# A change to a kernel

A Trainium2 kernel in raw Bass. Each change is traced through the code before it is run; then its result is given, and at the end why.

## The inputs

From the reference program:

~~~python
D_MODEL = 1024
BATCH = 1
SEQ = 512
DEPTH = 1
D_MIX = D_MODEL
D_A = D_MIX // 2
D_B = D_MIX - D_A
CHUNK = 128
H_A = 4
HD_A = D_A // H_A
H_B = 4
HD_B = D_B // H_B
CONV_W = 31
D_FF = 4 * D_MODEL
IN_COLS = 2 * D_A + 2 * D_B
EPS = 1e-6
HEAD_DIM = 64
DSA_HEADS = 8
DIFF_HEADS = 4
DIFF_DIM = 64
IDX_HEADS = 8
IDX_DIM = 64
TOPK_MAX = 256
D_FF_2 = 4 * D_MODEL
ROPE_THETA = 10000.0
Q_BLOCK = 128
NEG = -1e30
DSA_W = DSA_HEADS * HEAD_DIM
DIFF_W = DIFF_HEADS * 2 * DIFF_DIM
MIX_W = DSA_W + DIFF_W
IN_SIZES = (DSA_W, DSA_W, DSA_W,
            IDX_HEADS * IDX_DIM, IDX_DIM, IDX_HEADS,
            DIFF_W, DIFF_W, DIFF_W)
IN_COLS_2 = int(sum(IN_SIZES))
SPLIT_POINTS = tuple(int(v) for v in np.cumsum(IN_SIZES)[:-1])
f32 = jnp.float32
_drawn_inputs = setup_inputs
def setup_inputs(seed=0):
    out = dict(first_inputs(seed))
    for name, value in second_inputs(seed + 1).items():
        if name != "x":
            out[name + "_2"] = value
    return out
def setup_inputs(seed=0):
    import zlib
    import numpy as np
    out = dict(_drawn_inputs(seed))
    spreads = {}
    factors = {'sgu_ln_g': 9.54,
     'sgu_ln_b': 23.607,
     'conv_ln_b': 3.391,
     'g_post_mix_2': 3.989,
     'g_pre_mlp_2': 12.617,
     'g_post_mlp_2': 45.136,
     'g_diff_sub_2': 12.129,
     'lambda_q1_2': 43.528,
     'lambda_k1_2': 200.0,
     'lambda_q2_2': 2.781,
     'sgu_b': 3.059}
    for name, (base, spread) in spreads.items():
        noise = np.random.default_rng([zlib.crc32(name.encode()), seed]).standard_normal(out[name].shape)
        drawn = base * np.exp(spread * noise) if base else spread * noise
        out[name] = __import__('jax').numpy.asarray(drawn.astype(out[name].dtype))
    for name, factor in factors.items():
        out[name] = (out[name] * factor).astype(out[name].dtype)
    return out
~~~

## The kernel

This version passes the check below. Parts that the changes do not touch are left out, as marked.

~~~python
from contextlib import ExitStack
import math
import numpy as np
import concourse.bass as bass
from concourse import mybir
F32 = mybir.dt.float32
F32R = mybir.dt.float32r
ALU = mybir.AluOpType
ACT = mybir.ActivationFunctionType
P = 128
D = 1024
S = 512
KT = D // P
TB = S // P
FF = 4 * D
FT = FF // P
FH = FT // 2
# ... lines 18 to 43 left out
C_IDXK = C_FF1 + 4 * FH
C_QI = C_IDXK + 1
# ... lines 46 to 51 left out
C_FF2 = C_OUT2 + 8
# ... lines 53 to 55 left out
E_P2 = E_FF1 + 2 * FH
E_VD = E_P2 + 13
# ... lines 58 to 67 left out
PIECES = {19: 1, 20: 1, 21: 1, 27: 2, 30: 2, 31: 2, 32: 2}
# ... lines 69 to 79 left out
def pieces_at(n):
    if n < min(PIECES):
        return range(0)
    first = sum(PIECES.get(m, 3) for m in range(min(PIECES), n))
    return range(first, first + PIECES.get(n, 3))
# ... lines 85 to 89 left out
def rope_tokens(g):
    return LATER if g < 2 else slice(0, S)
# ... lines 92 to 100 left out
for _name, _n in (("norm1", 8), ("norm2", 8), ("final", 8), ("pre_mix", 8), ("post_mix", 8),
                  ("pre_mlp", 8), ("conv_b", 4), ("conv_g", 4), ("conv_lb", 4),
# ... lines 103 to 105 left out
NCOLS = _at
ROW_BS, ROW_LAM = 0, S
NROWS = S + 4 * HD
# ... lines 109 to 116 stand in the diff
def run_of(p):
    return next(run for run in range(len(PAIR_RUNS)) if p in pairs_of(run))
def place_in(p):
# ... lines 120 to 124 left out
def slot_of(p, role):
    first, _, count = PAIR_RUNS[run_of(p)]
    return (first + 2 * count + role) % SLOTS
def free_at(p, role):
    first = PAIR_RUNS[run_of(p)][0]
    return first - SLOTS + (slot_of(p, role) - first) % SLOTS + 1
def evacuations(f):
    return E_FF1 + f if f < 2 * FH else E_FF2 + f - 2 * FH
def square_bank(p):
    return 3 if p in (pairs_of(2)[-1], pairs_of(3)[-1]) else 5
def build(nc, a):
    ctx = ExitStack()
    with ctx:
# ... lines 138 to 146 left out
        def sem(name):
            return ctx.enter_context(nc.semaphore(name))
# ... lines 149 to 184 left out
        tmp = [sb(f"tmp{i}", [P, S]) for i in range(4)]
# ... lines 186 to 217 left out
        ropey = at("ropey", [P, 2, 2, S], F32, ul_at + 16384)
        probs4 = at("probs4", [P, 4, S], F32, ul_at + 24576)
        ym = at("ym", [P, KT, S], F32, uh_at + 8192)
        y0, y1 = x[:, 0:TB], x[:, TB:2 * TB]
        x4_rows = nc.dram_tensor("x4_rows", (TB, P, D), F32, kind="Internal").ap()
        post = at("post", [P, D], F32, behind + 8192)
# ... lines 224 to 236 left out
        cosr = at("cosr", [P, S], F32, behind + 10240)
        sinr = at("sinr", [P, S], F32, behind + 12288)
# ... lines 239 to 246 left out
        bank = [ctx.enter_context(nc.psum_tensor(f"bank{i}", [P, S], F32)) for i in range(8)]
# ... lines 248 to 265 left out
        high_ready, split_ready, chunk_done = sem("high_ready"), sem("split_ready"), sem("chunk_done")
# ... lines 267 to 269 left out
        sums_done, totals_ready, sd_ready, rn_ready, bc_done, bc_used = (
            sem("sums_done"), sem("totals_ready"), sem("sd_ready"), sem("rn_ready"), sem("bc_done"), sem("bc_used"))
        xh_ready, xl_ready, sq_ready, sq_added = sem("xh_ready"), sem("xl_ready"), sem("sq_ready"), sem("sq_added")
        x1_ready, part_done, conv_pool = sem("x1_ready"), sem("part_done"), sem("conv_pool")
        x1_kept, tap_ready, first_even_done = sem("x1_kept"), sem("tap_ready"), sem("first_even_done")
        evacuated, down_out = sem("evacuated"), sem("down_out")
# ... lines 276 to 288 left out
        scaled_part, t_made, t_rounded, t_ready = (
            sem("scaled_part"), sem("t_made"), sem("t_rounded"), sem("t_ready"))
        sum_made, sum_rounded, sum_ready = sem("sum_made"), sem("sum_rounded"), sem("sum_ready")
        product_done, product_kept, part_added = sem("product_done"), sem("product_kept"), sem("part_added")
        raised, row_scaled = sem("raised"), sem("row_scaled")
        natural_done, even_out_done = sem("natural_done"), sem("even_out_done")
# ... lines 295 to 300 stand in the diff
        logit_done, relu_out, score_step, top_step = (
            sem("logit_done"), sem("relu_out"), sem("score_step"), sem("top_step"))
# ... lines 303 to 313 left out
        first_squares, first_bias, first_gained, last_squares, last_root, last_factor, last_gained, first_scaled = (
            sem("first_squares"), sem("first_bias"), sem("first_gained"), sem("last_squares"), sem("last_root"),
            sem("last_factor"), sem("last_gained"), sem("first_scaled"))
# ... lines 317 to 324 left out
        def product_bank(p, i):
            return bank[(7 * place_in(p) + i + FIRST_BANK[run_of(p)]) % 5][:, EARLY]
# ... lines 327 to 332 left out
        def by_token(ap):
            return ap.rearrange("p (n half) -> p half n", half=2)
        def two(ap):
            return ap.rearrange("p (half n) -> p half n", half=2)
        def quarters(ap, i):
            return two(ap)[:, :, P * i:P * i + P]
        block = ctx.enter_context(nc.Block())
        @block.sync
        def _(sp):
            stream = a["wstream"]
            for k in range(KT):
                if k == 0:
                    sp.dma_start(raw[0][:, 0:512], stream[0][:, 0:512]).then_inc(half_loaded, 16)
                sp.dma_start(x[:, k], a["xT"][k]).then_inc(x_loaded[k], 16)
                if k == 3:
                    sp.dma_start(raw[0][:, 512:], stream[0][:, 512:]).then_inc(raw_loaded[0], 16)
            for c in (1, 2, 3):
                sp.dma_start(raw[c][:], stream[c]).then_inc(raw_loaded[c], 16)
            def load_rounds(first, last):
                with sp.Fori(first, last) as i:
                    for c in range(SLOTS):
                        sp.wait_ge(split_ready, i * SLOTS + (c - SLOTS + 1))
                        sp.dma_start(raw[c][:], stream[bass.ds(i * SLOTS + c, 1), :, :].rearrange("a p n -> (a p) n")
                                     ).then_inc(raw_loaded[c], 16)
            def load(n):
# ... lines 358 to 364 stand in the diff
                    for part in range(2):
                        p0 = 64 * (hh % 2) + 32 * part
                        sp.dma_start(dst[p0:p0 + 32, 2 * m + hh // 2], ropey[32 * hh:32 * hh + 32, g % 2, part]
                                     ).then_inc(rope_moved[g % 2], 16)
            moving = (C_OUT2 - 1) // SLOTS
            def load_range(first, last):
                middle = -(-first // SLOTS)
                for n in range(first, middle * SLOTS):
# ... lines 373 to 376 left out
            def load_behind_pairs(run):
                first, last = chunk_of(pairs_of(run)[0]), chunk_of(pairs_of(run)[-1]) + 2
                for n in range(first + SLOTS, last + SLOTS):
                    sp.wait_ge(sum_made, 4 * (pairs_of(run)[0] + (n - SLOTS - first) // 2 + 1))
# ... lines 381 to 383 left out
            load_range(C_FF1 + FH + SLOTS, C_FF1 + 2 * FH + SLOTS)
            load_behind_pairs(1)
            load_range(C_FF1 + 3 * FH + SLOTS, moving * SLOTS)
# ... lines 387 to 391 left out
            load_range((moving + 3) * SLOTS, C_FF2 + PLAIN + SLOTS)
# ... lines 393 to 396 left out
            def store(t, d):
                ds = slice(512 * d, 512 * d + 512)
                sp.dma_start(a["out"][t][:, ds], x4rows[:, t, ds]).then_inc(stored, 16)
            for t in range(TB):
                if t:
                    sp.wait_ge(pool_result, t)
                    store(t - 1, 0)
                sp.wait_ge(result, t + 1)
                store(t, 1)
            sp.wait_ge(result, TB + 1)
            store(TB - 1, 0)
            sp.wait_ge(stored, 16 * 2 * TB)
        @block.gpsimd
        def _(pool):
# ... lines 411 to 431 left out
            for i in range(4):
# ... lines 433 to 440 left out
                nc.gpsimd.tensor_tensor(wl[0][:, quarter], raw[0][:, quarter], wh[0][:, quarter].bitcast(F32),
                                        ALU.subtract).then_inc(half_split if i < 3 else split_ready, 1)
# ... lines 443 to 590 left out
        def _(pe):
# ... lines 592 to 837 left out
            def out1_last(o):
# ... lines 839 to 844 left out
                if o >= 4:
                    pe.wait_ge(xl_ready, KT + o - 3)
# ... lines 847 to 879 left out
            def feed_first(c0, e0, xl0, i, squares, between=None):
# ... lines 881 to 884 left out
                pe.wait_ge(xl_ready, xl0 + KT)
# ... lines 886 to 895 left out
            def pair(p):
                n, run = chunk_of(p), run_of(p)
                e = evacuations(tile_pair(p))
                alone = place_in(p) == 0
# ... lines 900 to 902 left out
                if alone:
                    pe.wait_ge(evacuated, e - 2)
                    if run == 3:
                        pe.wait_ge(down_out, 16 + TB + 1)
                else:
                    pe.wait_ge(part_added, 5 * p - 3)
                product(out[0], slot[0], 0, lambda k: xh[:, k, EARLY], lambda k: xl[:, k, EARLY]
                        ).then_inc(product_done, 1)
                if alone:
                    if run in (0, 2):
                        pe.wait_ge(t_ready, 16 if run else 6)
                    if run == 3:
                        pe.wait_ge(down_out, 16 + TB + 2)
                else:
                    pe.wait_ge(part_added, 5 * p - 2)
                product(out[1], slot[0], 1, lambda k: xh[:, 4 + k, EARLY], lambda k: xl[:, 4 + k, EARLY]
                        ).then_inc(product_done, 1)
                if run == 3 and alone:
# ... lines 921 to 926 stand in the diff
                else:
                    pe.wait_ge(part_added, 5 * p)
                product(out[2], slot[1], 1, lambda k: t_high[1][:, k], lambda k: t_low[1][:, k]
                        ).then_inc(product_done, 1)
                pe.wait_ge(sum_ready, 4 * p + 2)
                pe.wait_ge(evacuated, e if alone else e - 1)
                product(out[3], slot[1], 0, lambda k: t_high[0][:, k], lambda k: t_low[0][:, k]
# ... lines 934 to 941 stand in the diff
                        ).then_inc(product_done, 1)
                pe.wait_ge(sum_ready, 4 * p + 4)
# ... lines 944 to 947 left out
                pe.wait_ge(part_added, 5 * p + 1)
                product(out[6], slot[3], 0, lambda k: t_high[3][:, k], lambda k: t_low[3][:, k]
                        ).then_inc(chunk_done, 2)
            def spread_kept():
                pe.wait_ge(sum_ready, 4 * len(pairs_of(0)))
                norm_spread(5)
# ... lines 954 to 963 stand in the diff
                    pe.wait_ge(split_ready, dn0 + c + 1)
                    if kk == 0 and h:
                        pe.wait_ge(down_out, 8 * h + o - 1)
                    chunk_transposed((dn0 + c) % SLOTS, bank[4 + o][:], uh, ul, tiles0=8 * kk,
                                     operand=(ul_ready, h * FH + 8 * kk) if o == 0 else None,
                                     start=kk == 0, stop=kk == 1, hooks={0: spread_kept} if c == h == 0 else {})
                with pe.Fori(1, 4) as r:
                    for c in range(4):
                        o, kk = divmod(c, 2)
                        pe.wait_ge(split_ready, r * 4 + (dn0 + c + 1))
                        if kk == 0:
                            pe.wait_ge(down_out, r * 2 + (8 * h + o - 1))
# ... lines 976 to 980 left out
            def project(n, u, operand=None, hooks={}, tokens=slice(0, S)):
                pe.wait_ge(split_ready, n + 1)
                if n == C_QI + 3:
                    pe.wait_ge(down_out, 16)
                else:
                    pe.wait_ge(evacuated, E_P2 + u - 3)
                out = bank[5] if n == C_QI + 3 else bank[u % 4]
                chunk_transposed(n % SLOTS, out[:, tokens], xh, xl, operand=operand, hooks=hooks, tokens=tokens)
            def logits(i0):
                for i in range(i0, i0 + 4):
                    tb, h = 1 + i // HEADS, i % HEADS
                    N = (tb + 1) * P
                    if i in (0, 4):
                        pe.wait_ge(rope_moved[i // 4], 16 * 8)
                    if i == 0:
                        pe.wait_ge(ki_moved, 64)
                        pe.wait_ge(down_out, 16)
                        pe.wait_ge(wnat_ready, 1)
                        pe.wait_ge(evacuated, E_P2 + 5)
                        pe.wait_ge(bc_used, 8)
# ... lines 1001 to 1009 left out
            pe.wait_ge(bc_used, 7)
# ... lines 1011 to 1014 left out
            pe.wait_ge(evacuated, E_P2 + 1)
# ... lines 1016 to 1059 left out
            def values(n):
# ... lines 1061 to 1068 left out
                else:
# ... lines 1070 to 1072 left out
                    elif tb == 0:
                        pe.wait_ge(xl_ready, 3 * KT + 4 + h - 1)
# ... lines 1075 to 1085 left out
            def out2_part(o, k, slot, out):
                pe.wait_ge(xl_ready, 3 * KT + (k + 4) % 8 + 1)
                ws = slice(k % 4 * 256 + o % 2 * P, k % 4 * 256 + o % 2 * P + P)
                return three(out[:], wh[slot][:, ws], wl[slot][:, ws], xh[:, k], xl[:, k], k % 4 == 0, k % 4 == 3)
            def out2_piece(piece):
                o, k = divmod(piece, 4)
                n = C_OUT2 + o // 2
                if k == 0:
# ... lines 1094 to 1097 left out
                    if o == 1:
                        pe.wait_ge(xl_ready, 3 * KT + DIFF_HEADS)
# ... lines 1100 to 1114 left out
            def step(n):
                if n + 2 < TILES:
                    scores(n + 2)
                if n in SPREAD_AT and SPREAD_AT[n] < 2:
                    h = SPREAD_AT[n]
                    pe.wait_ge(bc_used, 8 + h)
# ... lines 1121 to 1129 left out
                if n in SPREAD_AT and SPREAD_AT[n] == 2:
                    pe.wait_ge(bc_used, 10)
                    norm_spread(10)
                if n in SPREAD_AT and SPREAD_AT[n] == 3:
                    pe.wait_ge(xl_ready, 3 * KT + 3)
# ... lines 1135 to 1141 left out
            def out2(m, ks):
                n = C_OUT2 + 4 + m
                pe.wait_ge(split_ready, n + 1)
                if m == 0 and ks[0] == 0:
                    pe.wait_ge(xl_ready, 3 * KT + 4 + 3)
# ... lines 1147 to 1162 left out
            norm_sums_last(12, 5 * KT)
            norm_spread(12)
            keep_warm(WARM_MIDDLE)
# ... lines 1166 to 1172 stand in the diff
                    pe.wait_ge(split_ready, n + 1)
                    if j == 0 and d == 1:
                        pe.wait_ge(evacuated, E_FF2 + (h + 1) * FH)
                    for t in order:
# ... lines 1177 to 1192 stand in the diff
                            mm(out, uh[:, f, ts], low, start=False, stop=False)
                            last = mm(out, ul[:, f, ts], high, start=False, stop=f == 15)
                        if j == 7 and t != order[-1]:
# ... lines 1196 to 1211 left out
            for h in range(2):
                if h == 0:
                    feed_first(C_FF2, E_FF2, 4 * KT, 13, 6 * KT)
                for p in pairs_of(2 + h):
                    pair(p)
                for d in range(2):
                    rows_group(C_FF2 + 2 * FH * h + FH + 8 * d, h, d)
        @block.scalar
        def _(act):
# ... lines 1221 to 1236 left out
            def norm_rb(i, out):
                act.wait_ge(bc_done, i + 1)
                A(out[:], NB[:], ACT.Copy).then_inc(bc_used, 1)
# ... lines 1240 to 1266 left out
            def sigmoid(j):
                act.wait_ge(evacuated, 2 * j + 2)
                A(tmb[j][:], tmp[j][:], ACT.Sigmoid).then_inc(sig_ready, 1)
            def head_in(h):
                act.wait_ge(centered, h + 1)
                if h >= 2:
                    act.wait_ge(bc_used, h)
# ... lines 1274 to 1276 left out
            def head_out(h):
                act.wait_ge(bc_used, h + 2)
# ... lines 1279 to 1287 left out
            def u_gelu(j):
                act.wait_ge(evacuated, E_U + j + 1)
                A(ug[:, j], tmp[j % 2][:], ACT.Gelu).then_inc(u_ready, 1)
# ... lines 1291 to 1361 left out
            for k in range(KT):
                act.wait_ge(x1_ready, k + 1)
                A(two(xh[:, k]), by_token(x1_bank[k % 4][:]), ACT.Copy, scale=col("norm2", k)).then_inc(xh_ready, 1)
                A(two(x[:, k]), by_token(x1_bank[k % 4][:]), ACT.Copy).then_inc(x1_kept, 1)
                act.wait_ge(x1_kept, k + 1)
                square(x[:, k])
            def scaled_parts(k, gain):
                if k % 4 >= 2:
                    act.wait_ge(t_ready, 2 * k - 2)
                for b, part, columns in zip(t_banks[k], (k % 4, 4 + k % 4), (EARLY, LATE)):
                    A(b[:, EARLY], x[:, part, columns], ACT.Copy, scale=col(gain, part)).then_inc(scaled_part, 1)
            def t_round(k):
                act.wait_ge(t_made, 4 * k + 4)
                for sides, b in zip(t_sides, t_banks[k]):
                    A(sides[:, :, 0, k % 4], two(b[:]), ACT.Copy).then_inc(t_rounded, 1)
# ... lines 1377 to 1385 left out
            def keep_product(p):
                act.wait_ge(product_done, 6 * p + 1)
                if place_in(p):
                    act.wait_ge(part_added, 5 * p - 3)
                A(two(first_product(p)), by_token(product_bank(p, 0)), ACT.Copy).then_inc(product_kept, 1)
            def raise_tile(p, i):
                f = tile_pair(p) + i
                act.wait_ge(evacuated, evacuations(f) + 1)
                A(pair_buffer(p, i), pair_buffer(p, i), ACT.Relu).then_inc(raised, 1)
                act.wait_ge(raised, 2 * p + i + 1)
                A(uh[:, f % FH], pair_buffer(p, i), ACT.Square).then_inc(uh_ready, 1)
# ... lines 1397 to 1400 left out
            def plain_tiles(c0, first, norm, k0, p, gain):
                def evacuate(c):
                    act.wait_ge(chunk_done, c0 + c + 1)
                    act.wait_ge(ul_ready, first + c - 1) if c >= 2 else act.wait_ge(sq_added, 6 * KT if first else 2 * KT)
                    A(two(sq[c % 2][:]), by_token(bank[c % 4][:]), ACT.Relu).then_inc(evacuated, 1)
                def squared(c):
                    act.wait_ge(evacuated, evacuations(first + c) + 1)
                    A(uh[:, c], sq[c % 2][:], ACT.Square).then_inc(uh_ready, 1)
                    A(sq[c % 2][:], sq[c % 2][:], ACT.Square).then_inc(square_ready, 1)
                scaled_parts(k0, gain)
                if first:
                    act.wait_ge(xl_ready, 5 * KT)
                else:
                    act.wait_ge(xl_ready, 2 * KT)
                    act.wait_ge(sq_added, 2 * KT)
                scaled_parts(k0 + 1, gain)
                t_round(k0)
                evacuate(0)
                t_round(k0 + 1)
                scaled_parts(k0 + 2, gain)
                squared(0)
                evacuate(1)
                scaled_parts(k0 + 3, gain)
                t_round(k0 + 2)
                squared(1)
                evacuate(2)
                t_round(k0 + 3)
# ... lines 1428 to 1439 left out
            def pair_tiles(run):
                keep_product(pairs_of(run)[0])
                for p in pairs_of(run):
# ... lines 1443 to 1452 left out
            act.wait_ge(xl_ready, KT + 6)
# ... lines 1454 to 1458 left out
            act.wait_ge(down_out, 8)
            pair_tiles(1)
            act.wait_ge(chunk_done, C_FF1 + 3 * FH)
            act.dma_start(cosr[:], a["cos"]).then_inc(tables_loaded, 16)
            act.dma_start(sinr[:], a["sin"]).then_inc(tables_loaded, 16)
            act.wait_ge(gain_ready, 1)
            for k in range(KT):
                act.wait_ge(down_out, 8 + k + 1)
# ... lines 1467 to 1473 left out
            A(nlam[:, 2:4], nlam[:, 0:2], ACT.Exp).then_inc(lam_exp, 1)
            act.wait_ge(tables_scaled, 2)
# ... lines 1476 to 1482 stand in the diff
                        p0 = 64 * (hh % 2) + 32 * part
                        act.dma_start(dst[p0:p0 + 32, 2 * m + hh // 2, cs], ropey[32 * hh:32 * hh + 32, g % 2, part, cs]
                                      ).then_inc(rope_moved[g % 2], 16)
            act.wait_ge(ki_ready, 1)
# ... lines 1487 to 1540 left out
                    act.wait_ge(turned, turns_to(n - 1) + e + 1)
                    A(pT[n % 2][e][:, 0:N], bank[turn_bank[e]][:, 0:N], ACT.Copy).then_inc(pT_ready, 1)
            def keep_output(h):
# ... lines 1544 to 1550 stand in the diff
                act.wait_ge(o_kept, h + 1)
                A(sq[h % 2][:], kept[h][:], ACT.Square).then_inc(head_sq, 1)
            def head_roots(n):
                act.wait_ge(sums_done, n // 8 * 2 + 7)
                A(sd[:, 0:8], NB[:, 0:8], ACT.Sqrt).then_inc(sd_ready, 1)
            def head_high(h):
                act.wait_ge(chunk_done, C_OUT2)
                act.wait_ge(bc_used, 9 + h)
                A(xh[:, 4 + h], kept[h][:] if h < 2 else NB[:], ACT.Copy).then_inc(xh_ready, 1)
            def step(n):
# ... lines 1561 to 1571 left out
                for piece in pieces_at(n):
                    o, k = divmod(piece, 4)
                    if k == 3:
# ... lines 1575 to 1578 left out
                        A(two(ym[:, o]), by_token(bank[(2, 7)[o % 2]][:]), ACT.Copy).then_inc(evacuated, 1)
# ... lines 1580 to 1605 left out
            def keep_x4(k):
                act.wait_ge(xl_ready, 4 * KT + k + 1)
# ... lines 1608 to 1613 left out
            for k in range(KT):
                if k == 0:
                    act.wait_ge(x4_begun, 1)
                    A(quarters(xh[:, 0], 0), quarters(x4_bank[0][:], 0), ACT.Copy, scale=col("pre_mlp", 0)).then_inc(x4_half_high, 1)
                    act.wait_ge(x4_ready, 1)
                    A(quarters(xh[:, 0], 1), quarters(bank[3][:], 1), ACT.Copy, scale=col("pre_mlp", 0)).then_inc(xh_ready, 1)
# ... lines 1620 to 1625 stand in the diff
                    square(x[:, k - 1])
            keep_x4(KT - 1)
            act.wait_ge(x4_kept, KT)
            square(x[:, KT - 1])
            act.wait_ge(xl_ready, 4 * KT + 6)
            act.wait_ge(bc_used, 13)
            plain_tiles(C_FF2, 2 * FH, 13, 4, pairs_of(2)[0], "pre_mlp")
            pair_tiles(2)
            for k in range(KT):
                act.wait_ge(x4_turned, k + 1)
                for b in range(4):
                    act.dma_start(x4_rows.rearrange("t (c j) d -> j (t c) d", j=32)[:, :, k * P + 32 * b:k * P + 32 * b + 32],
# ... lines 1638 to 1641 left out
            act.wait_ge(chunk_done, C_FF2 + 2 * FH)
            pair_tiles(3)
            act.wait_ge(chunk_done, C_FF2 + 3 * FH)
            act.dma_start(post[:], a["post"].partition_broadcast(P)).then_inc(post_loaded, 16)
            for i in range(4):
                act.wait_ge(x4_saved[i], 16 * KT)
# ... lines 1648 to 1655 stand in the diff
                A(tmb[t][:], y1[:, t], ACT.Square, scale=row_scale[:, t:t + 1],
                  accum_out=row_squares[:, 4 + t:5 + t]).then_inc(last_squares, 1)
                act.wait_ge(last_squares, t + 1)
# ... lines 1659 to 1671 left out
        def _(dve):
            V = nc.vector
            chain = [0]
            def link(ins):
                chain[0] += 1
                ins.then_inc(dve_chain, 1)
                dve.wait_ge(dve_chain, chain[0])
            def mul(out, p, q):
                return V.tensor_tensor(out, p, q, ALU.mult)
# ... lines 1681 to 1691 left out
            def low_part(k, src, gain):
                dve.wait_ge(xh_ready, lows[0] + 1)
                V.scalar_tensor_tensor(out=two(xl[:, k]), in0=src, scalar=gain, in1=two(xh[:, k].bitcast(F32)),
                                       op0=ALU.mult, op1=ALU.subtract).then_inc(xl_ready, 1)
                lows[0] += 1
            def low_of(k, src):
                dve.wait_ge(xh_ready, lows[0] + 1)
                V.tensor_tensor(xl[:, k], src, xh[:, k].bitcast(F32), ALU.subtract).then_inc(xl_ready, 1)
                lows[0] += 1
            def lam_products():
                link(mul(tmp[0][:, 0:HD], rows[:, ROW_LAM:ROW_LAM + HD], rows[:, ROW_LAM + HD:ROW_LAM + 2 * HD]))
                V.reduce_sum(nlam[:, 0:1], tmp[0][:, 0:HD], mybir.AxisListType.X).then_inc(lam_dots, 1)
                link(mul(tmp[1][:, 0:HD], rows[:, ROW_LAM + 2 * HD:ROW_LAM + 3 * HD], rows[:, ROW_LAM + 3 * HD:]))
                V.reduce_sum(nlam[:, 1:2], tmp[1][:, 0:HD], mybir.AxisListType.X).then_inc(lam_dots, 1)
# ... lines 1706 to 1718 left out
            V.memset(tmp[0][:], 0.0).then_inc(zeros_ready, 1)
# ... lines 1720 to 1734 left out
            dve.wait_ge(bc_used, 1)
            def value(j):
                dve.wait_ge(chunk_done, C_GLU + 2 * j + 1)
                mul(two(gpad[:, j, PAD:]), by_token(bank[(2 * j) % 4][:]), two(rb[:])).then_inc(evacuated, 1)
            def gate(j):
                dve.wait_ge(chunk_done, C_GLU + 2 * j + 2)
                mul(two(tmp[j][:]), by_token(bank[(2 * j + 1) % 4][:]), two(rb[:])).then_inc(evacuated, 1)
            def glu(j):
                dve.wait_ge(sig_ready, j + 1)
                mul(gpad[:, j, PAD:], gpad[:, j, PAD:], tmb[j][:]).then_inc(glu_ready, 1)
            steps = [0]
            def conv(taps):
                for i in range(steps[0], steps[0] + taps):
# ... lines 1748 to 1763 left out
                    else:
                        out = (conv_o if t % 2 else conv_a)[:, j % 2] if t >= TAPS - 2 else acc
                        ins = V.scalar_tensor_tensor(out=out, in0=src, scalar=w, in1=acc, op0=ALU.mult, op1=ALU.add)
# ... lines 1767 to 1940 left out
            def t_sums(k, part, gain):
                first, second = x[:, k % 4], x[:, 4 + k % 4]
# ... lines 1943 to 2026 left out
            def scaled_down(k, n0, done0):
# ... lines 2028 to 2030 left out
                V.tensor_tensor(two(x[:, k]), down, two(x[:, k]), ALU.add).then_inc(down_out, 1)
            def plain_run(c0, norm, k0, p, gain):
# ... lines 2033 to 2047 left out
                dve.wait_ge(t_ready, 2 * k0 + 8)
# ... lines 2049 to 2085 left out
            dve.wait_ge(bc_used, 6)
            link(mul(rb[:], rb[:], rb[:]))
            second = pairs_of(1)[0]
# ... lines 2089 to 2099 left out
            mul(fgp[:], col("final", 0, 8), col("pre_mix", 0, 8)).then_inc(gain_ready, 1)
            dve.wait_ge(gain_ready, 1)
            for k in range(KT):
                scaled_down(k, C_FF1 + 3 * FH, 8)
                low_part(k, two(x[:, k]), fgp[:, k:k + 1])
                if k == 0:
                    dve.wait_ge(uh_ready, 2 * FH)
# ... lines 2107 to 2113 left out
            link(V.reciprocal(rn[:, 0:4], sd[:, 0:4]))
            link(mul(stats[:, 0, 0:4], rn[:, 0:4], NB[:, 4:8]))
            mul(rn[:, 4:8], stats[:, 0, 0:4], rn[:, 0:4]).then_inc(second_mean, 1)
            dve.wait_ge(sd_ready, 8)
            link(V.reciprocal(stats[:, 1, 0:4], sd[:, 4:8]))
            mul(rn1[:], stats[:, 1, 0:4], rn[:, 0:4]).then_inc(rn_ready, 2)
            dve.wait_ge(bc_done, 7)
            dve.wait_ge(tables_loaded, 32)
            mul(cosr[:], cosr[:], NB[:]).then_inc(tables_scaled, 1)
            mul(sinr[:], sinr[:], NB[:]).then_inc(tables_scaled, 1)
# ... lines 2124 to 2127 left out
            link(mul(two(tmp[0][0:32, :]), by_token(b0[0:32, :]), two(cosr[0:32, :])))
            link(mul(two(tmp[1][0:32, :]), by_token(b0[32:64, :]), two(sinr[0:32, :])))
            link(V.tensor_tensor(tmb[0][0:32, :], tmp[0][0:32, :], tmp[1][0:32, :], ALU.subtract))
            link(mul(two(tmp[0][0:32, :]), by_token(b0[32:64, :]), two(cosr[0:32, :])))
            link(mul(two(tmp[1][0:32, :]), by_token(b0[0:32, :]), two(sinr[0:32, :])))
            V.tensor_tensor(tmb[1][0:32, :], tmp[0][0:32, :], tmp[1][0:32, :], ALU.add).then_inc(ki_ready, 1)
            dve.wait_ge(bc_used, 7)
            V.scalar_tensor_tensor(out=two(tmp[3][64:96, :]), in0=by_token(b0[64:96, :]), scalar=IDX_SCALE, in1=two(rb[64:96, :]),
# ... lines 2136 to 2145 stand in the diff
            def rope_second(g, n, second):
                dve.wait_ge(chunk_done, n + 2)
                cs = rope_tokens(g)
                mul(two(tmp[1][:, cs]), by_token(second[:, cs]), two(sinr[:, cs])).then_inc(rope_step, 1)
                mul(two(tmp[2][:, cs]), by_token(second[:, cs]), two(cosr[:, cs])).then_inc(evacuated, 1)
# ... lines 2151 to 2171 stand in the diff
                    N = (tb + 1) * P
                    dve.wait_ge(relu_out, i + 1)
                    w = wnat[:, tb, h:h + 1]
# ... lines 2175 to 2177 left out
                    else:
                        dve.wait_ge(score_step, i)
                        ins = V.scalar_tensor_tensor(out=work[:, tb, 0:N], in0=relus[i % 4][:, 0:N], scalar=w,
                                                     in1=work[:, tb, 0:N], op0=ALU.mult, op1=ALU.add)
                    ins.then_inc(score_step, 1)
                    if h == HEADS - 1:
                        dve.wait_ge(score_step, i + 1)
                        link(V.tensor_tensor(work[:, tb, N - P:N], work[:, tb, N - P:N], mask[:, S - P:], ALU.add))
# ... lines 2186 to 2206 left out
            def x3_scale(k):
                if k == 0:
                    dve.wait_ge(bc_used, 8)
# ... lines 2210 to 2271 left out
            def head_low(h):
                if h == 2:
                    dve.wait_ge(xl_ready, 3 * KT + 2)
                    lows[0] += 2
                dve.wait_ge(xh_ready, lows[0] + 1)
                V.tensor_tensor(xl[:, 4 + h], NB[:], xh[:, 4 + h].bitcast(F32), ALU.subtract).then_inc(xl_ready, 1)
                lows[0] += 1
            def step(n):
# ... lines 2280 to 2302 left out
                if n in SPREAD_AT:
                    h = SPREAD_AT[n]
                    dve.wait_ge(bc_done, 9 + h)
                    V.scalar_tensor_tensor(out=kept[h][:] if h < 2 else NB[:], in0=kept[h][:], scalar=diff_gain[:],
                                           in1=NB[:], op0=ALU.mult, op1=ALU.mult).then_inc(bc_used, 1)
# ... lines 2308 to 2334 left out
            for k in range(KT):
# ... lines 2336 to 2339 left out
                if k < KT - 1:
                    V.tensor_tensor(two(ym[:, k]), by_token(bank[OUT2_BANKS[k % 4]][:]), two(ym[:, k]), ALU.add).then_inc(evacuated, 1)
# ... lines 2342 to 2352 left out
            def x4_first():
# ... lines 2354 to 2356 left out
                mul(early, quarters(ym[:, 0], 0), quarters(NB[:], 0)).then_inc(y_scaled, 1)
                mul(late, quarters(ym[:, 0], 1), quarters(NB[:], 1)).then_inc(y_scaled, 1)
# ... lines 2359 to 2363 left out
            def x4_scale(k):
# ... lines 2365 to 2367 left out
                mul(x4_bank[k % 3][:], ym[:, k], NB[:]).then_inc(y_scaled if k < KT - 1 else bc_used, 1)
            def x4_sum(k):
# ... lines 2370 to 2373 left out
                else:
                    dve.wait_ge(bc_used, 13)
                V.tensor_tensor(out, out, x[:, k], ALU.add).then_inc(x4_ready, 1)
            def x4_low(k):
# ... lines 2378 to 2380 left out
                for i, (wait, src, signal) in enumerate(((x4_half_high, x4_bank[0], x4_half_low),
                                                         (xh_ready, bank[3], xl_ready))):
                    dve.wait_ge(wait, lows[0] + 1 if i else 1)
                    V.scalar_tensor_tensor(out=quarters(xl[:, 0], i), in0=quarters(src[:], i), scalar=col("pre_mlp", 0),
                                           in1=quarters(xh[:, 0].bitcast(F32), i), op0=ALU.mult, op1=ALU.subtract
                                           ).then_inc(signal, 1)
# ... lines 2387 to 2397 left out
            plain_run(C_FF2, 13, 4, pairs_of(2)[0], "pre_mlp")
            pair_run(2)
            dve.wait_ge(rn_ready, 14)
            link(mul(row_scale[:], rn[:, 0:TB], rn[:, 0:TB]))
            link(mul(row_weight[:], row_scale[:], row_scale[:]))
            link(V.reciprocal(row_weight[:], row_weight[:]))
            V.tensor_scalar(row_weight_mean[:], row_weight[:], 1.0 / D, None, ALU.mult).then_inc(row_scaled, 1)
            def rows_out(n0, done0, i):
                if i < 3:
                    dve.wait_ge(rows_done, done0 + i + 1)
                else:
                    dve.wait_ge(chunk_done, n0 + 8)
            for k in range(KT):
                if k >= 4:
                    dve.wait_ge(x4_saved[k % 4], 64)
# ... lines 2413 to 2420 stand in the diff
            weight_sums_first(first)
            weight_rest(first, 0)
            weight_rest(first, 1)
            weight_sums_last(first)
            weight_rest(first, 2)
            weight_rest(first, 3)
            for i, t in enumerate(ROW_ORDER[1]):
                rows_out(C_FF2 + FH + 8, 3, i)
                V.tensor_copy(y1[:, t], bank[t][:]).then_inc(down_out, 1)
# ... lines 2430 to 2438 stand in the diff
            link(V.tensor_scalar(row_bias[:], row_squares[:, 0:TB], 1.0 / D, EPS, ALU.mult, ALU.add))
# ... lines 2440 to 2452 stand in the diff
                V.scalar_tensor_tensor(out=x4rows[:, t, 512:], in0=bank[t][:], scalar=row_factor[:, t:t + 1],
                                       in1=x4rows[:, t, 512:], op0=ALU.mult, op1=ALU.add).then_inc(result, 1)
# ... lines 2455 to 2529 left out
~~~

## The check

Each version is built for the chip and then run in the instruction-level simulator with its race detector on. The run must end, and the outputs must be finite and agree with the reference within bounds. A version can fail by a data race, a semaphore race, a deadlock, NaN or inf, wrong values, a read of memory that it has not written, or a refusal by the build. The simulator fills memory that was never written with NaN and refuses most reads of bytes that still belong to an earlier tile. The race detector takes semaphore waits and drains, with what follows from them, as order. Queue order serves between TensorE's matmuls and transposes, except in the row-tile case below; on another engine it does not order a compute instruction's write after an earlier compute instruction's read, whatever the distance. It also counts as data races, when nothing orders them, two engines on one PSUM bank and 32-partition quadrant, reads included; two matmuls from different row tiles of one tiling mode into one bank and quadrant; and two Pool instructions in which different Q7 cores both read or both write the same 16 partitions, the cores being counted from each operand's start partition. A wait on an engine's compute instruction covers its earlier compute instructions. Most reads of SBUF or PSUM bytes last written under another tensor's name are refused, padding included.

## Change 1, to the kernel above

~~~diff
--- before.py
+++ after.py
@@ -109,8 +109,8 @@
 PAIR_RUNS = ((C_FF1 + PLAIN, PLAIN, FH // 2 - PLAIN // 2), (C_FF1 + 2 * FH, FH, FH // 2),
              (C_FF2 + PLAIN, 2 * FH + PLAIN, FH // 2 - PLAIN // 2),
              (C_FF2 + 2 * FH, 3 * FH, FH // 2))
-FIRST_BANK = (3, 0, 3, 1)
-ROW_ORDER = ((0, 1, 2, 3), (1, 2, 3, 0))
+FIRST_BANK = (3, 2, 3, 1)
+ROW_ORDER = ((0, 1, 2, 3), (1, 2, 3, 0), (2, 3, 1, 0))
 def pairs_of(run):
     first = sum(count for _, _, count in PAIR_RUNS[:run])
     return range(first, first + PAIR_RUNS[run][2])
@@ -295,6 +295,7 @@
         gain_ready, second_mean, lam_dots, x3_ready = (
             sem("gain_ready"), sem("second_mean"), sem("lam_dots"), sem("x3_ready"))
         tables_scaled, rope_step, rope_ready = sem("tables_scaled"), sem("rope_step"), sem("rope_ready")
+        first_rope, second_rope = sem("first_rope"), sem("second_rope")
         rope_moved = [sem("rope_moved_even"), sem("rope_moved_odd")]
         ki_ready, ki_moved, wi_transposed, wnat_ready = (
             sem("ki_ready"), sem("ki_moved"), sem("wi_transposed"), sem("wnat_ready"))
@@ -358,7 +359,7 @@
                 sp.wait_ge(split_ready, n - SLOTS + 1)
                 sp.dma_start(raw[n % SLOTS][:], stream[n]).then_inc(raw_loaded[n % SLOTS], 16)
             def move_rope(g, dst, m):
-                sp.wait_ge(rope_ready, g + 1)
+                sp.wait_ge(rope_ready, g - 5)
                 if g == 7:
                     sp.wait_ge(logit_done, 24)
                 for hh in range(4):
@@ -921,6 +922,8 @@
                     pe.wait_ge(down_out, 16 + TB + 3)
                 if alone and run in (0, 2):
                     pe.wait_ge(t_ready, 16 if run else 8)
+                if alone and run == 1:
+                    pe.wait_ge(down_out, 8)
                 pe.wait_ge(sum_ready, 4 * p + 1)
                 if alone:
                     pe.wait_ge(evacuated, e - 1)
@@ -934,8 +937,6 @@
                         ).then_inc(product_done, 1)
                 pe.wait_ge(sum_ready, 4 * p + 3)
                 pe.wait_ge(evacuated, e)
-                if alone and run == 1:
-                    pe.wait_ge(down_out, 8)
                 if alone and run == 3:
                     pe.wait_ge(down_out, 16 + TB + 4)
                 product(out[4], slot[2], 0, lambda k: t_high[2][:, k], lambda k: t_low[2][:, k]
@@ -954,10 +955,7 @@
             def feed_forward(h, c0):
                 for p in pairs_of(h):
                     pair(p)
-                if h == 0:
-                    pe.wait_ge(part_added, 5 * p + 3)
-                else:
-                    pe.wait_ge(evacuated, evacuations(2 * FH - 1))
+                pe.wait_ge(part_added, 5 * p + 3)
                 dn0 = c0 + 2 * FH * h + FH
                 for c in range(4):
                     o, kk = divmod(c, 2)
@@ -1166,7 +1164,7 @@
             def rows_group(n0, h, d):
                 tail = 6 if h and d else 8
                 last_pair = pairs_of(2 + h)[-1]
-                order = ROW_ORDER[h < d]
+                order = ROW_ORDER[2 if d == 0 else 1 - h]
                 for j in range(tail):
                     n = n0 + j
                     s = n % SLOTS
@@ -1177,16 +1175,16 @@
                         ts = slice(t * P, t * P + P)
                         out = bank[t if d else 4 + t][:]
                         if j == d == 0:
-                            if t == 0:
-                                pe.wait_ge(part_added, 5 * last_pair + 3 + 2 * h)
+                            if t >= 2:
+                                pe.wait_ge(sum_ready, 4 * last_pair + 4)
                             elif t == 1:
                                 pe.wait_ge(ul_ready, tile_pair(last_pair))
                             else:
-                                pe.wait_ge(sum_ready, 4 * last_pair + 4)
+                                pe.wait_ge(part_added, 5 * last_pair + 3 + 2 * h)
                         for kk in range(2):
                             f = 2 * j + kk
                             ws = slice(kk * 512, kk * 512 + 512)
-                            if d == 0 and t == 0:
+                            if d == 0 and t == order[0]:
                                 pe.wait_ge(ul_ready, 2 * FH + h * FH + f + 1)
                             high, low = wh[s][:, ws], wl[s][:, ws]
                             mm(out, uh[:, f, ts], high, start=f == 0, stop=False)
@@ -1476,7 +1474,7 @@
             norm_rb(6, rb)
             norm_rb(7, rb2)
             def move_rope(g, dst, m):
-                act.wait_ge(rope_ready, g + 1)
+                act.wait_ge(evacuated, E_P2 + 1 + 2 * g + 2)
                 cs = rope_tokens(g)
                 for hh in range(4):
                     for part in range(2):
@@ -1544,7 +1542,7 @@
                 act.wait_ge(pv_done, 4 * (h + 1))
                 if h == 0:
                     act.wait_ge(ki_moved, 64)
-                    act.wait_ge(rope_ready, 6)
+                    act.wait_ge(evacuated, E_VD)
                 if h >= 2:
                     act.wait_ge(sums_done, 6 + h)
                 A(kept[h][:], bank[1 if h == 3 else 6][:], ACT.Copy).then_inc(o_kept, 1)
@@ -1620,6 +1618,10 @@
                 else:
                     act.wait_ge(x4_ready, k + 1)
                     A(xh[:, k], x4_bank[k % 3][:], ACT.Copy, scale=col("pre_mlp", k)).then_inc(xh_ready, 1)
+                if k == KT - 1:
+                    act.wait_ge(xl_ready, 4 * KT + 6)
+                    act.wait_ge(bc_used, 13)
+                    scaled_parts(4, "pre_mlp")
                 if k:
                     keep_x4(k - 1)
                     act.wait_ge(x4_kept, k)
@@ -1648,8 +1650,8 @@
             for t in range(TB):
                 act.dma_start(x4rows[:, t], x4_rows[t]).then_inc(x4_moved, 16)
             act.wait_ge(row_scaled, 1)
-            for t in range(TB):
-                act.wait_ge(down_out, 16 + 2 * TB + t + 1)
+            for i, t in enumerate(ROW_ORDER[2]):
+                act.wait_ge(down_out, 16 + 2 * TB + i + 1)
                 A(tmp[t][:], y0[:, t], ACT.Square, scale=row_scale[:, t:t + 1], accum_out=row_squares[:, t:t + 1]).then_inc(first_squares, 1)
             def last_rows(t):
                 act.wait_ge(last_added, t + 1)
@@ -2136,10 +2138,10 @@
                                    op0=ALU.mult, op1=ALU.mult).then_inc(evacuated, 1)
             def rope_first(g, n, first):
                 dve.wait_ge(chunk_done, n + 1)
-                if g:
-                    dve.wait_ge(rope_ready, g)
-                else:
-                    dve.wait_ge(ki_ready, 1)
+                if g > 6:
+                    dve.wait_ge(rope_ready, g - 6)
+                else:
+                    dve.wait_ge(evacuated, E_VD)
                 cs = rope_tokens(g)
                 mul(two(tmp[0][:, cs]), by_token(first[:, cs]), two(cosr[:, cs])).then_inc(rope_step, 1)
                 mul(two(tmb[3][:, cs]), by_token(first[:, cs]), two(sinr[:, cs])).then_inc(evacuated, 1)
@@ -2151,21 +2153,42 @@
             def rope_even(g):
                 if g >= 2:
                     dve.wait_ge(rope_moved[g % 2], 128 * (g // 2))
-                dve.wait_ge(rope_step, 3 * g + 2)
+                dve.wait_ge(rope_step, 3 * (g - 6) + 2)
                 cs = rope_tokens(g)
                 V.tensor_tensor(ropey[:, g % 2, 0, cs], tmp[0][:, cs], tmp[1][:, cs], ALU.subtract).then_inc(rope_step, 1)
             def rope_odd(g, out0):
                 cs = rope_tokens(g)
                 dve.wait_ge(evacuated, out0 + 2)
-                dve.wait_ge(rope_step, 3 * g + 3)
+                dve.wait_ge(rope_step, 3 * (g - 6) + 3)
                 V.tensor_tensor(ropey[:, g % 2, 1, cs], tmp[2][:, cs], tmb[3][:, cs], ALU.add).then_inc(rope_ready, 1)
             def rope_join(g, out0):
                 rope_even(g)
                 rope_odd(g, out0)
             def early_rope(g):
-                rope_first(g, C_QI + 2 * g, bank[(2 * g + 1) % 4])
-                rope_second(g, C_QI + 2 * g, bank[5 if g == 1 else (2 * g + 2) % 4])
-                rope_join(g, E_P2 + 1 + 2 * g)
+                n, out0 = C_QI + 2 * g, E_P2 + 1 + 2 * g
+                cs = rope_tokens(g)
+                first = by_token(bank[(2 * g + 1) % 4][:, cs])
+                second = by_token(bank[5 if g == 1 else (2 * g + 2) % 4][:, cs])
+                cosines, sines = two(cosr[:, cs]), two(sinr[:, cs])
+                dve.wait_ge(chunk_done, n + 1)
+                if g:
+                    dve.wait_ge(evacuated, out0)
+                else:
+                    dve.wait_ge(ki_ready, 1)
+                mul(two(tmp[0][:, cs]), first, cosines).then_inc(first_rope, 1)
+                dve.wait_ge(first_rope, 2 * g + 1)
+                mul(first, first, sines).then_inc(first_rope, 1)
+                dve.wait_ge(chunk_done, n + 2)
+                mul(two(tmp[2][:, cs]), second, cosines).then_inc(second_rope, 1)
+                dve.wait_ge(second_rope, 2 * g + 1)
+                mul(second, second, sines).then_inc(second_rope, 1)
+                if g >= 2:
+                    dve.wait_ge(rope_moved[g % 2], 128 * (g // 2))
+                dve.wait_ge(first_rope, 2 * g + 2)
+                V.tensor_tensor(two(ropey[:, g % 2, 1, cs]), two(tmp[2][:, cs]), first, ALU.add).then_inc(evacuated, 1)
+                dve.wait_ge(second_rope, 2 * g + 2)
+                V.tensor_tensor(two(ropey[:, g % 2, 0, cs]), two(tmp[0][:, cs]), second, ALU.subtract
+                                ).then_inc(evacuated, 1)
             def index_scores(i0):
                 for i in range(i0, i0 + 4):
                     tb, h = 1 + i // HEADS, i % HEADS
@@ -2413,8 +2436,8 @@
                 V.transpose(x4_stage[k % 4][:].rearrange("p (t c j) -> p t c j", t=TB, c=4),
                             x[:, k].rearrange("p (t c j) -> p t c j", t=TB, c=4)).then_inc(x4_turned, 1)
             dve.wait_ge(x4_turned, KT)
-            for t in range(TB):
-                rows_out(C_FF2 + FH, 0, t)
+            for i, t in enumerate(ROW_ORDER[2]):
+                rows_out(C_FF2 + FH, 0, i)
                 V.tensor_copy(y0[:, t], bank[4 + t][:]).then_inc(down_out, 1)
             first = pairs_of(3)[0]
             dve.wait_ge(down_out, 16 + TB)
@@ -2430,9 +2453,9 @@
             for i in range(4):
                 dve.wait_ge(x4_saved[i], 16 * KT)
             pair_run(3)
-            for t in range(TB):
-                rows_out(C_FF2 + 3 * FH, 6, t)
-                dve.wait_ge(down_out, 16 + TB + t + 1)
+            for i, t in enumerate(ROW_ORDER[2]):
+                rows_out(C_FF2 + 3 * FH, 6, i)
+                dve.wait_ge(down_out, 16 + TB)
                 V.tensor_tensor(y0[:, t], bank[4 + t][:], y0[:, t], ALU.add).then_inc(down_out, 1)
             dve.wait_ge(post_loaded, 16)
             dve.wait_ge(first_squares, TB)
@@ -2440,13 +2463,15 @@
             mul(row_bias[:], row_bias[:], row_weight[:]).then_inc(first_bias, 1)
             for t in range(TB):
                 mul(y0[:, t], y0[:, t], post[:, 0:512]).then_inc(first_gained, 1)
+            dve.wait_ge(down_out, 16 + 3 * TB)
+            link(V.tensor_copy(bank[4][:], post[:, 512:]))
             dve.wait_ge(x4_moved, 16 * TB)
             def last_add(t):
                 dve.wait_ge(rows_done, 9 + t + 1)
                 V.tensor_tensor(y1[:, t], bank[t][:], y1[:, t], ALU.add).then_inc(last_added, 1)
             def last_gain(t):
                 dve.wait_ge(last_added, t + 1)
-                mul(bank[t][:], y1[:, t], post[:, 512:]).then_inc(last_gained, 1)
+                mul(bank[t][:], y1[:, t], bank[4][:]).then_inc(last_gained, 1)
             def row_result(t):
                 dve.wait_ge(last_gained, t + 1)
                 dve.wait_ge(last_factor, t + 1)
~~~

### Trace

1. The diff, hunk by hunk.
 - FIRST_BANK[1] goes from 0 to 2, and ROW_ORDER gains (2, 3, 1, 0).
 - New semaphores `first_rope` and `second_rope`.
 - SP `move_rope` waits `rope_ready` g - 5.
 - In `pair`, the run 1 wait on `down_out` 8 moves from before out[4] to before out[2].
 - `feed_forward` waits `part_added` 5p+3 for both halves.
 - `rows_group` takes a new order for d == 0 and regroups its bank waits.
 - ACT `move_rope` and `keep_output` wait on `evacuated`.
 - ACT's x4 loop gains `scaled_parts(4, "pre_mlp")` at k == KT-1.
 - `first_squares` follows ROW_ORDER[2].
 - `rope_first`, `rope_even` and `rope_odd` are renumbered from g = 6.
 - `early_rope` is rewritten to work in place in PSUM.
 - The y0 copies and adds follow ROW_ORDER[2].
 - `post[:, 512:]` is copied to bank[4] for `last_gain`.

2. FIRST_BANK. `product_bank` is (7*place + i + first) % 5. Run 1, place 0 now gives out[0..4] = banks 2, 3, 4, 0, 1. The first half's down products use bank[4+o] in the printed part, and only out[2] meets bank 4. Its new line `pe.wait_ge(down_out, 8)` precedes it. Run 1 has 8 pairs, and the last has 49+2 = 51, so out[0..4] are banks 1, 2, 3, 4, 0.

3. Is bank 4 free when `feed_forward(1)` starts after `part_added` 5p+3? In a later pair, out[1] takes the bank of the previous out[3] after `part_added` 5p-2, which is 5(p-1)+3. So +3 releases out[3], which is bank 4. Bank 5 comes at c = 2, after the o == 0 chunks waited for `ul_ready`. The suspicion closes.

4. Can the earlier `down_out` 8 wait hang? ACT already waits `down_out` 8 before `pair_tiles(1)`, so no product is kept before it. DVE's lines between `bc_used` 6 and the pairs are left out, but nothing printed makes `down_out` 8 need out[2]. No cycle is seen.

5. `rows_group`. For h=0 d=1, the index is 1 and for h=1 d=1 it is 0, as `h < d` gave. For d=0 the order is 2, 3, 1, 0. Banks 6 and 7 wait `sum_ready`, bank 5 waits `ul_ready`, and bank 4 waits `part_added`, each as before per t. The per-f `ul_ready` wait sits at t == order[0] = 2, the first user. `rows_out(..., i)` counts `rows_done` by place, and DVE, ACT and PE share the order. Run 3's adds wait 16+TB = 20, which covers every y0 copy. This closes.

6. `early_rope`, g = 0: `first_rope` reaches 1 after tmp[0] is made, and the in-place product on `first` waits for it. `second_rope` does the same for `second`. The odd add waits `first_rope` 2 and the even subtraction `second_rope` 2. For g = 2 the numbers are 5 and 6, and `rope_moved[0]` is 128, one move of 8 DMAs. For g = 5 the last `evacuated` value is E_P2+1+12 = E_P2+13 = E_VD. Each instruction has one PSUM tensor input, and PSUM writes are 4-byte, as the Trainium skill's PSUM page asks.

7. Does PE overwrite a bank in use? u = 5 takes bank 1 (u = 1) after `evacuated` E_P2+2, now the odd add, the last reader of `first`. u = 6 takes bank 2 after E_P2+3, the even subtraction. For g = 1, `second` is bank 5, and logits wait E_P2+5. tmp[0] and tmp[2] are rewritten for g only after E_P2+1+2g, both joins of g-1. Closed.

8. g = 6: `rope_first` waits E_VD, `rope_even` waits `rope_step` 2 and `rope_odd` 3. g = 7 waits `rope_ready` 1, then 5 and 6. SP's g - 5 gives 1 and 2 for g = 6 and 7. The calls that say which engine moves which g are left out.

9. bank[4] as the copy of `post`: `down_out` 16+3*TB covers the last y0 add from banks 4 to 7, the last group uses banks 0 to 3, and `link` orders the copy before `last_gain`. However, `last_gain` now reads y1 from SBUF and bank[4] from PSUM, one PSUM input, so it is legal.

10. `scaled_parts(4, "pre_mlp")` in the x4 loop. At k = 7, ACT waits `xl_ready` 38 and `bc_used` 13, then writes `t_banks[4]`, EARLY halves, from x[:, 0] and x[:, 4]. Those parts were kept at iterations 1 and 5, and `x4_kept` 6 was awaited at iteration 6. k % 4 = 0, so there is no `t_ready` wait. The inputs are sound. `scaled_part` goes from 8 (k = 0..3, two each) to 10.

11. Is the old call gone? After the loop ACT runs `plain_tiles(C_FF2, 2 * FH, 13, 4, ...)`. The first part of its body is printed and untouched: `scaled_parts(k0, gain)` comes first, unconditionally, with k0 = 4. So the same two PSUM halves are written again, and `scaled_part` goes to 12 before `scaled_parts(5)` runs.

12. What holds DVE off between the two calls? The first call's increments are the signal that `t_banks[4]` is filled. DVE's `t_sums` wait line is left out, but `scaled_part` is the semaphore that this write raises, two per k, and 10 is the full count for k = 4. DVE then works on `t_banks[4]` towards `t_made` 4*4+4, which `t_round` reads back. Meanwhile ACT issues `keep_x4(6)`, `square(x[:, 6])`, `keep_x4(7)`, waits `x4_kept`, squares x[:, 7], and only then writes the banks a second time. Its waits there, `xl_ready` 38 and `bc_used` 13, were already met at k = 7, and none concerns the sums. Nothing printed orders the second ACT write against DVE's accesses to the same PSUM banks.

13. The count is also two ahead. 12, the full count for k = 5, is met by the repeated k = 4 write, so DVE may take `t_banks[5]` before `scaled_parts(5)` writes it, while ACT writes there. The Trainium skill's PSUM page states that two engines on one bank and quadrant at once are a collision. No printed wait is made unreachable by extra increments, so a hang is unlikely. All increments are ACT's, so the semaphore itself is ordered.

14. Weighing. The rope rewrite, the bank rotation and the row order close on their lines. The duplicated `scaled_parts(4)` stands: a second unguarded ACT write to banks that DVE has been released to use, and a shifted count for every later k. Damaged values would follow, but the unordered accesses are met first, so a data race on the `t_banks` is forecast.

Verdict before the run: it fails with a data race (chance of passing: 6 in 100).

### Result

The version failed with a data race.

~~~text
PsumBankConflict: PSUM bank conflict (core 0): Activation WRITE(bank6) and the earlier DVE READ(bank6) both use PSUM bank 6, partitions 0-31, and nothing orders them: the earlier instruction is DVE instruction #1043 and engine Activation is only synchronized with DVE instructions through #1039.
Prior Instruction I-12488 : DVE TensorScalarPtr wait:S[t_made]>=19 out=[dt.float32@bank7_set+256:[[512, 128], [1, 256]]] in=[dt.float32@x_49_set+2048:[[4096, 128], [1, 256]], dt.float32@cols_72_set+44:[[193, 128], [1, 1]], dt.float32@bank6_set+256:[[512, 128], [1, 256]]] op0=AluOpType.mult reverse0=False op1=AluOpType.subtract reverse1=False apply_transpose=False is_tensor_scalar_addr=False is_scalar_tensor_tensor=True is_tensor_tensor_scan=False negate_second_output=False  update:S[t_made]++1
Current Instruction I-9725 : ACT Activation wait:S[bc_used]>=13 out=[dt.float32@bank6_set:[[512, 128], [1, 256]]] in=[dt.float32@x_49_set:[[4096, 128], [1, 256]], 0, dt.float32@cols_72_set+40:[[193, 128], [1, 1]], 0] func=ActivationFunctionType.Copy  update:S[scaled_part]++1
~~~

## Trying a fix

Steps 11 and 12 found this fault. The message's Activation write to bank6 after `bc_used` 13 is the repeated `scaled_parts(4, "pre_mlp")`, met by DVE's `t_made` 19 read. Only the second half's call in `plain_tiles` must go; the first half still needs its own.

~~~diff
--- before.py
+++ after.py
@@ -1406,5 +1406,6 @@
                     A(uh[:, c], sq[c % 2][:], ACT.Square).then_inc(uh_ready, 1)
                     A(sq[c % 2][:], sq[c % 2][:], ACT.Square).then_inc(square_ready, 1)
-                scaled_parts(k0, gain)
+                if not first:
+                    scaled_parts(k0, gain)
                 if first:
                     act.wait_ge(xl_ready, 5 * KT)
~~~

With `first` equal to 2 * FH, `t_banks[4]` is written once, and `scaled_part` returns to 10 for k = 4 and 12 for k = 5. The first half keeps its call, since `first` is 0 there. The early write now stands before `keep_x4(6)`, so the left-out bank table and `t_sums` could hide a second conflict; the waits on `xl_ready` 38 and `bc_used` 13 likely cover it. The other hunks closed in the trace. Chance of passing: 84 in 100.

The patched version passed the check.

The patched version passed in the simulator and was not run on a chip. The patch cures the fault: the repeated write and its two counts are gone, with no wait added and no part of change 1 given up. The forecast's "likely" rests on the left-out bank table and `t_sums` lines. No other printed place needs mending. No run tested a hunk alone.

## Why change 1 failed

The deciding rule, in the task's check and on the Trainium skill's PSUM page, goes by bank and 32-partition quadrant, so disjoint columns of one bank do not help. Before change 1, the call in `plain_tiles` was the only write for k = 4, ahead of the sums that it released.

Where the accesses overlap on a chip, the PSUM page measures, for a ScalarE write against a VectorE read, `PSUM_COLLISION` and mostly wrong data in the read, while a write that collided only with a read landed intact. That overlap was not run.

The trace in hindsight. The forecast was right, and for the real cause. Step 11 decided it by finding the second unconditional call with k0 = 4; step 12 found no printed wait that orders the second write after DVE's accesses, and the message confirms that for one of the banks.

Step 12 rested on a left-out `t_sums` wait for the release of DVE, now supported by the message's operands. Step 13's early take of `t_banks[5]` rests on the same kind of unseen wait and was not shown; the patched version has no extra count, so that doubt is gone there. Steps 4 and 8 left DVE and call lines unseen. The passing run, with those hunks kept, supports the bank rotation, rope rewrite and row order in the simulator, together and not one by one.

To carry over. When a change hoists a producer call ahead of a helper, check whether the helper still makes the same call: count the semaphore increments and ask which wait protects the second write from the consumer that the first one released.
